# A change to a kernel

A Trainium2 kernel in raw Bass. Each change is traced through the code before it is run; then its result is given, and at the end why.

## The inputs

From the reference program:

~~~python
D_MODEL = 1024
BATCH = 1
SEQ = 256
DEPTH = 2
N_CONV_LAYERS = DEPTH // 2
N_MLA_LAYERS = DEPTH - N_CONV_LAYERS
CONV_WIDTH = 3
V_HEAD_DIM = 128
N_HEADS = D_MODEL // V_HEAD_DIM
QK_NOPE_DIM = 128
QK_ROPE_DIM = 64
KV_LORA_RANK = D_MODEL // 4
Q_LORA_RANK = 3 * D_MODEL // 8
D_FF = -(-8 * D_MODEL // (3 * 256)) * 256
ROPE_THETA = 10000.0
RMS_EPS = 1e-6
Q_BLOCK = 128
DEPTH_2 = 1
EPS = 1e-6
GRID_W = 64
D_MIX = D_MODEL
GLA_HEADS = 4
GLA_DK = 64
GLA_DV = 128
GLA_KEY_WIDTH = GLA_HEADS * GLA_DK
GLA_WIDTH = GLA_HEADS * GLA_DV
GLA_GATE_RANK = 16
GLA_GATE_NORM = 16.0
GLA_CHUNK = 64
ATT_HEADS = 8
ATT_KV_HEADS = 2
ATT_HEAD_DIM = 64
ATT_WIDTH = ATT_HEADS * ATT_HEAD_DIM
ATT_KV_WIDTH = ATT_KV_HEADS * ATT_HEAD_DIM
N_GROUPS = 8
EXPERTS_PER_GROUP = 8
N_EXPERTS = N_GROUPS * EXPERTS_PER_GROUP
TOP_K = 2
D_EXPERT = 512
MOE_BLOCK = 128
D_IN = 2336
_drawn_inputs = setup_inputs
def setup_inputs(seed=0):
    out = dict(first_inputs(seed))
    for name, value in second_inputs(seed + 1).items():
        if name != "x":
            out[name + "_2"] = value
    return out
def setup_inputs(seed=0):
    import zlib
    import numpy as np
    out = dict(_drawn_inputs(seed))
    spreads = {}
    factors = {'conv_ffn_norm_g': 3.571,
     'kv_norm_g': 6.471,
     'kv_latent_norm_g': 5.748,
     'mla_norm_g': 8.0,
     'mla_q_norm_g': 8.0,
     'mla_ffn_norm_g': 3.34,
     'gla_up_fwd_bias_2': 3.766,
     'gla_up_bwd_bias_2': 4.036,
     'gla_out_gain_2': 4.461,
     'q_norm_gain_2': 3.543,
     'k_norm_gain_2': 4.444,
     'att_out_gain_2': 4.831,
     'norm2_gain_2': 2.947,
     'b_group_2': 8.0,
     'b_expert_2': 7.219,
     'final_gain_2': 2.826}
    for name, (base, spread) in spreads.items():
        noise = np.random.default_rng([zlib.crc32(name.encode()), seed]).standard_normal(out[name].shape)
        drawn = base * np.exp(spread * noise) if base else spread * noise
        out[name] = __import__('jax').numpy.asarray(drawn.astype(out[name].dtype))
    for name, factor in factors.items():
        out[name] = (out[name] * factor).astype(out[name].dtype)
    return out
~~~

## The kernel

This version passes the check below. Parts that the changes do not touch are left out, as marked.

~~~python
import concourse.bass as bass
from concourse import mybir
import numpy as np
F32 = mybir.dt.float32
F32R = mybir.dt.float32r
I32 = mybir.dt.int32
U32 = mybir.dt.uint32
ALU = mybir.AluOpType
ACT = mybir.ActivationFunctionType
AX = mybir.AxisListType.X
P = 128
T = 256
TT = T // P
D = 1024
KD = D // P
EPS = 1e-6
DFF = 2816
JC = D // 256
JF = DFF // 256
# ... lines 20 to 32 left out
QUAD = P // CAP
BIG_NEG = -3.0e38
# ... lines 35 to 41 stand in the diff
U_CONV = 0
N_CONV = 4 * JC
U_FFN1 = U_CONV + N_CONV
N_FFN = 3 * JF
U_MLA = U_FFN1 + N_FFN
N_MLA = 14
U_FFN2 = U_MLA + N_MLA
U_WIN = U_FFN2 + N_FFN
N_WIN = 10
U_WOUT = U_WIN + N_WIN
U_MOE = U_WOUT + 4
# ... lines 53 to 55 left out
for _name, _n in (("conv_norm", 8), ("conv_w", 24), ("ffn1_norm", 8), ("kv_norm", 8), ("mla_norm", 8),
                  ("ffn2_norm", 8), ("norm1", 8), ("kv_latent", 2), ("q_norm", 3), ("att_out", 4),
                  ("up_f_bias", 2), ("up_b_bias", 2), ("gla_out", 1), ("final_norm", 8), ("norm2", 8)):
    ROWS[_name] = _at
    _at += _n
NROWS = _at
# ... lines 62 to 68 stand in the diff
NCONST = _at
N_EYE = CONST["iota"][0]
def shape_constants():
    c = np.zeros((P, NCONST), np.float32)
    def put(name, a):
        at, n = CONST[name]
        c[:, at:at + n] = a
    p = np.arange(P)
    put("ident", np.eye(P))
    put("iota", np.arange(64)[None, :] + 0 * p[:, None])
    put("before", p[:, None] < p[None, :])
    put("ones", 1.0)
    tri = np.where(p[None, :] <= p[:, None], 0.0, BIG_NEG)
    put("causal", np.concatenate([tri, np.zeros((P, P)), tri], axis=1))
# ... lines 83 to 89 stand in the diff
        row, col = (t // 64).astype(np.float32), (t % 64).astype(np.float32)
        ang = np.concatenate([row[:, None] * inv, col[:, None] * inv], axis=1).astype(np.float32)
        at = CONST["ax_cos"][0] + 32 * tt
        c[:, at:at + 32] = np.cos(ang)
        at = CONST["ax_sin"][0] + 32 * tt
        c[:, at:at + 32] = np.sin(ang)
    freq = np.float32(10000.0) ** (-np.arange(0, 64, 2, dtype=np.float32) / np.float32(64))
    put("freq", freq[None, :] + 0 * p[:, None])
    put("half", -0.5)
    return c
def program(nc, a, consts_d, out):
    sems, chained = {}, {}
    def s(name):
        name = chained.get(name, name)
        if name not in sems:
            sems[name] = nc.alloc_semaphore(name)
        return sems[name]
    stages = {}
    for kind, runs in (
# ... lines 109 to 122 left out
        base = 0
        for tag, n in runs:
            stages[f"{tag}_{kind}"] = (f"all_{kind}", base)
            base += n
    for sem, runs in (
# ... lines 128 to 130 left out
        base = 0
        for tag, n in runs:
            stages[tag], chained[tag] = (sem, base), sem
            base += n
    def mark(name, n):
        sem, base = stages.get(name, (name, 0))
        return s(sem), base + n
    def sb(name, shape, dt=F32):
# ... lines 139 to 152 stand in the diff
    assert nc.lookup_mloc(wr).addr + 4 * KD * (NG + NE) >= behind + 4 * D
# ... lines 154 to 167 stand in the diff
          for q, name in enumerate(("oT_hi", "oT_lo"))]
    def const(name):
        at, n = CONST[name]
        return cst[:, at:at + n]
    ident = const("ident")
    def col(name, i=0):
        return pcol[:, ROWS[name] + i:ROWS[name] + i + 1]
    def wk(at, n):
        assert at + n <= WORK
        return work[:, at:at + n]
    def bank(b, n=512, at=0):
        return ps[:, b, at:at + n]
    def num(u, i=None):
        return u if i is None else i * RAW + u
    def load(sp, u, unit, i=None):
        src, n = unit
        if u >= RAW:
            sp.wait_ge(s("raw_read"), num(u - RAW + 1, i))
        sp.dma_start(raw[:, u % RAW, 0:n], src).then_inc(s(f"raw_full{u % RAW}"), 16)
    def load_pair(sp, q, unit):
        if q < 2:
# ... lines 189 to 240 stand in the diff
        return pe.matmul(out_ap, stat_lo, mov_hi, start=False, stop=last, skip_group_check=True)
    def keep_busy(pe, n, b):
        for _ in range(n):
            pe.matmul(bank(b), zeros[:, :], zeros[:, None, :].broadcast_to([P, 4, P]), start=True, stop=True, skip_group_check=True)
    def by_channel(pe, u, out_bank, x, i=None, ready=None, halves=False):
        if halves:
            pe.wait_ge(s("first_lo"), 1)
        else:
            unit_ready(pe, u, i)
        hi, lo = weights(u, KD, 256)
        for f in range(2):
            for k in range(KD):
                if halves and f == 0 and k == KD // 2:
                    unit_ready(pe, u, i)
                if ready is not None and f == 0 and k % 2 == 0:
                    pe.wait_ge(*mark(ready, k // 2 + 1))
                last = passes(pe, bank(out_bank, T, f * T), hi[:, k, f * P:(f + 1) * P], lo[:, k, f * P:(f + 1) * P],
                              x[0][:, k, :], x[1][:, k, :], k == 0, k == KD - 1)
        last.then_inc(s("used"), 1)
    def by_token(pe, u, outs, x, chunks, k, c, n, first, last_unit, cols=None, i=None, between=None, ready=None, tiles=range(TT)):
        unit_ready(pe, u, i)
        hi, lo = weights(u, k, c)
        for tt in tiles:
            for part in range(len(outs[tt])):
                for q, ch in enumerate(chunks):
                    if ready is not None and tt == 0 and part == 0 and q % 2 == 0:
                        pe.wait_ge(*mark(ready, ch // 2 + 1))
                    cs = slice(part * n, part * n + n) if cols is None else cols
                    last = passes(pe, outs[tt][part], x[0][:, ch, tt * P:(tt + 1) * P], x[1][:, ch, tt * P:(tt + 1) * P],
                                  hi[:, q, cs], lo[:, q, cs], first and q == 0, last_unit and q == len(chunks) - 1)
                if between is not None and (tt, part) in ((0, 1), (1, 0)):
                    last.then_inc(s("all_acc"), 1)
                    if tt:
                        between()
# ... lines 275 to 280 stand in the diff
            pe.wait_ge(*mark(f"{prev}_h", 3))
        for tt in range(TT):
            for part in range(2):
                pe.matmul(ACC[tt][part][:, 0:P], zeros[:, :], zeros[:, :], start=True, stop=False, skip_group_check=True)
# ... lines 285 to 287 left out
        return a[name][bass.ds(q, 1)].rearrange("a p n -> p (a n)"), a[name].shape[2]
    def conv_unit(kind, j):
# ... lines 290 to 299 stand in the diff
            size[4 * j + q] = UNIT
    for u in range(U_FFN1, U_MLA):
        size[u] = UNIT
    for q, (_, n) in enumerate(mla_units):
        size[U_MLA + q] = n
    for u in range(U_FFN2, U_WIN):
        size[u] = UNIT
    for q, (_, n) in enumerate(win_units):
        size[U_WIN + q] = n
    for q in range(4):
        size[U_WOUT + q] = UNIT
    def ahead_hi(act, u):
        split_hi(act, u + SPLIT, size[u + SPLIT])
    def ahead_lo(dve, u):
        split_lo(dve, u + SPLIT, size[u + SPLIT])
    zeros = sb("zeros", [P, P], F32R)
    sel = sb("sel", [P, TT, P])
# ... lines 317 to 334 left out
        for tt in range(TT):
# ... lines 336 to 339 left out
        pool.tensor_tensor(small[:, 4 + tt:5 + tt], small[:, 2 + tt:3 + tt], const("half")[:, 0:1], ALU.pow).then_inc(s("all_rstd"), 1)
    def norm_pool(pool, tag):
        for tt in range(TT):
# ... lines 343 to 350 left out
        for tt in range(TT):
# ... lines 352 to 354 left out
        for tt in range(TT):
# ... lines 356 to 374 left out
    def add_sums(dve, units_done, prev, split=None):
        for q in range(3):
            if split is not None and q % 2 == 0:
                last = lo_half(dve, split, q // 2)
                if q:
                    last.then_inc(s("raw_read"), 1)
# ... lines 381 to 391 left out
    def both_rstd_pool(pool, tag, at=4):
        pool.wait_ge(*mark(f"{tag}_mean", 1))
        pool.tensor_tensor(small[:, at:at + 2], small[:, 2:4], const("half")[:, 0:1].broadcast_to([P, 2]), ALU.pow).then_inc(s("all_rstd"), 1)
# ... lines 395 to 397 left out
        for tt in range(TT):
# ... lines 399 to 402 left out
        for tt in range(TT):
# ... lines 404 to 410 left out
    def operand_act(act, tag, psum_tag, banks, gain, dst, first=0, at=0, also=None):
        for b, (pb, n) in enumerate(banks):
            act.wait_ge(*mark(psum_tag, at + b + 1))
            if also is not None:
                act.wait_ge(*mark(also, b + 1))
            for q in range(n):
                k = first + 2 * b + q
                last = act.activation(dst[0][:, k, :], bank(pb, T, q * T), ACT.Copy, scale=gain(2 * b + q))
            last.then_inc(s("all_hi"), 1)
    def operand_dve(dve, tag, banks, gain, dst, first=0):
        for b, (pb, n) in enumerate(banks):
            dve.wait_ge(*mark(f"{tag}_hi", b + 1))
            for q in range(n):
                k = first + 2 * b + q
                last = dve.scalar_tensor_tensor(dst[1][:, k, :], bank(pb, T, q * T), gain(2 * b + q),
                                                dst[0][:, k, :].bitcast(F32), ALU.mult, ALU.subtract)
            last.then_inc(s("all_lo"), 1)
    NORM_BANKS = [(0, 2), (1, 2), (2, 2), (3, 2)]
# ... lines 429 to 437 left out
    def parameter_columns(pe, part, b):
# ... lines 439 to 443 left out
        pe.transpose(bank(b, n), work[0:n, ROW_AT + P * part:ROW_AT + P * part + P], ident[0:n, 0:n]).then_inc(s("pcol_T"), 1)
# ... lines 445 to 481 left out
    def conv_act(act):
# ... lines 483 to 488 left out
        for j in range(JC):
            u = conv_first_unit(j)
            def a_hi():
                act.wait_ge(s("cv_y"), 2 * j + 2)
                if j >= 2:
                    act.wait_ge(s("used"), conv_out_unit(j - 2) + 1)
                act.activation(aT_hi[:, j % 2].rearrange("p f t -> p (f t)"), wk(CV + 2048, 512), ACT.Copy)\
                    .then_inc(s("cv_ahi"), 1)
# ... lines 497 to 499 left out
            act.activation(wk(CV, 512), bank(conv_bank(j, 0)), ACT.Copy).then_inc(s("cv_c"), 1)
            ahead_hi(act, u)
            ahead_hi(act, u + 1)
            if j == JC - 1:
                a_hi()
            ahead_hi(act, u + 2)
            if j < JC - 1:
                a_hi()
            if j:
# ... lines 509 to 516 stand in the diff
        dve.tensor_copy(pcol[:, 0:N_FIRST], bank(7, N_FIRST)).then_inc(s("pcol"), 1)
        first_lo(dve)
        dve.wait_ge(s("pcol"), 1)
        operand_dve(dve, "cvx", NORM_BANKS, lambda k: col("conv_norm", k), xT)
        for u in range(1, SPLIT):
            split_lo(dve, u, size[u])
        dve_step(dve, dve.memset(wk(CV + 512, 2 * ZP), 0.0))
        for j in range(JC):
# ... lines 525 to 527 left out
            w = [[col("conv_w", 8 * tap + 2 * j + f) for tap in range(3)] for f in range(2)]
# ... lines 529 to 532 left out
            def a_lo():
                dve.wait_ge(s("cv_ahi"), j + 1)
                dve.tensor_tensor(aT_lo[:, j % 2].rearrange("p f t -> p (f t)"), wk(CV + 2048, 512),
                                  aT_hi[:, j % 2].rearrange("p f t -> p (f t)").bitcast(F32), ALU.subtract)\
                    .then_inc(s("cv_alo"), 1)
# ... lines 538 to 554 left out
            if j == ROWS_AT:
# ... lines 556 to 558 left out
                gain = pcol[:, ROWS["norm1"]:ROWS["norm1"] + KD]
                dve.tensor_tensor(gain, gain, pcol[:, ROWS["final_norm"]:ROWS["final_norm"] + KD], ALU.mult).then_inc(s("norm1_gain"), 1)
            if j == JC - 1:
                a_lo()
            ahead_lo(dve, u + 2)
            if j < JC - 1:
                a_lo()
            if 0 < j < JC - 1:
                ahead_lo(dve, u + 3)
            if j == ROWS_AT:
                rope_tables_dve(dve)
    FG = 4096
    def ffn_pe(pe, n, base):
        t = f"ffn{n}"
        prev, after = (("cv", "mla"), ("mla", "n1"))[n - 1]
        other_rows(pe, prev, t)
        def up(u, parity, i=None, ready=None):
            by_channel(pe, u, 2 * parity, xT, i, ready)
            if ready is not None:
                clear_acc(pe, prev)
                rstd_rows_pe(pe, t, RB_BANK)
            by_channel(pe, u + 1, 2 * parity + 1, xT, i)
            if ready is not None:
                pe.wait_ge(s("rb"), rb_turns[t])
        def down(u, slot_j, jj, i=None, last_block=False):
            pe.wait_ge(s(f"{t}_alo"), jj)
            last = by_token(pe, u, ACC, (aT_hi[:, slot_j], aT_lo[:, slot_j]), [0, 1], 2, D, 512, False, last_block, i=i,
                            between=first_rows(pe, t, after) if last_block else None)
            last.then_inc(s("used"), 1)
        up(base, 0, ready=f"{t}x_lo")
        with pe.Fori(0, (JF - 1) // 2) as i:
# ... lines 590 to 592 left out
        down(base + N_FFN - 1, (JF - 1) % 2, JF, last_block=True)
    def ffn_act(act, n, base, prev, gain):
        t = f"ffn{n}"
        squares_act(act, prev, t, 0)
        operand_act(act, f"{t}x", f"{t}_T", NORM_BANKS, gain, xT)
        squares_act(act, prev, t, 1)
        ahead_hi(act, base - 1)
        def gate(jj):
            act.wait_ge(s(f"{t}_g"), jj)
            act.activation(wk(FG, 512), wk(FG + 1024, 512), ACT.Silu).then_inc(s(f"{t}_silu"), 1)
        def a_hi(slot_j, jj, used, i=None):
            act.wait_ge(s(f"{t}_a"), jj)
            if used is not None:
                act.wait_ge(s("used"), num(used, i))
            act.activation(aT_hi[:, slot_j].rearrange("p f t -> p (f t)"), wk(FG + 512, 512), ACT.Copy)\
                .then_inc(s(f"{t}_ahi"), 1)
        ahead_hi(act, base)
        ahead_hi(act, base + 1)
        gate(1)
        a_hi(0, 1, None)
        with act.Fori(0, (JF - 1) // 2) as i:
            for q in range(2):
                u = base + 2 + 3 * q
                split_hi(act, u + SPLIT, UNIT, i)
                gate(i * 2 + (2 + q))
                a_hi((1 + q) % 2, i * 2 + (2 + q), u, i)
                split_hi(act, u + SPLIT + 1, UNIT, i)
                split_hi(act, u + SPLIT + 2, size[u + SPLIT + 2], i)
    def ffn_dve(dve, n, base, gain, prev):
        t = f"ffn{n}"
        add_sums(dve, base, prev, base + 1)
        operand_dve(dve, f"{t}x", NORM_BANKS, gain, xT)
        both_rstd_dve(dve, t)
        rstd_rows_dve(dve, t, 4)
        ahead_lo(dve, base - 1)
# ... lines 628 to 631 left out
        def gate(u, parity, jj0, i=None):
            dve.wait_ge(s("used"), num(u + 1, i))
            if jj0 is not None:
                dve.wait_ge(s(f"{t}_silu"), jj0)
            dve.tensor_tensor(two(wk(FG + 1024, 512)), two(bank(2 * parity)), rb2(2), ALU.mult).then_inc(s(f"{t}_g"), 1)
        def gated(u, parity, jj, jj0, i=None):
            dve.wait_ge(s("used"), num(u + 2, i))
            if jj0 is not None:
                dve.wait_ge(s(f"{t}_ahi"), jj0)
                dve.wait_ge(s(f"{t}_alo"), jj0)
            dve.tensor_tensor(two(wk(FG + 512, 512)), two(bank(2 * parity + 1)), rb2(2), ALU.mult).then_inc(s(f"{t}_u"), 1)
            dve.wait_ge(s(f"{t}_u"), jj)
            dve.wait_ge(s(f"{t}_silu"), jj)
            dve.tensor_tensor(wk(FG + 512, 512), wk(FG + 512, 512), wk(FG, 512), ALU.mult).then_inc(s(f"{t}_a"), 1)
        def a_lo(slot_j, jj):
            dve.wait_ge(s(f"{t}_ahi"), jj)
            dve.tensor_tensor(aT_lo[:, slot_j].rearrange("p f t -> p (f t)"), wk(FG + 512, 512),
                              aT_hi[:, slot_j].rearrange("p f t -> p (f t)").bitcast(F32), ALU.subtract)\
                .then_inc(s(f"{t}_alo"), 1)
        ahead_lo(dve, base)
        gate(base, 0, None)
        gated(base, 0, 1, None)
        a_lo(0, 1)
        with dve.Fori(0, (JF - 1) // 2) as i:
            for q in range(2):
                u = base + 2 + 3 * q
                split_lo(dve, u + SPLIT - 1, UNIT, i)
                gate(u, (1 + q) % 2, i * 2 + (1 + q), i)
                split_lo(dve, u + SPLIT, UNIT, i)
                gated(u, (1 + q) % 2, i * 2 + (2 + q), i * 2 + (1 + q), i)
                a_lo((1 + q) % 2, i * 2 + (2 + q))
                split_lo(dve, u + SPLIT + 1, UNIT, i)
    def rstd_dve(dve, tag, groups, at, n):
        for first, count, width in groups:
            last = dve.tensor_scalar(small[:, at + first - groups[0][0]:at + first - groups[0][0] + count],
                                     small[:, first:first + count], 1.0 / width, EPS, ALU.mult, ALU.add)
        last.then_inc(s("all_mean"), 1)
# ... lines 669 to 678 left out
    CHL = (xT_hi, xT_lo)
# ... lines 680 to 688 left out
        for tt in range(TT):
# ... lines 690 to 716 left out
    def mla_pe(pe):
        u = U_MLA
        other_rows(pe, "ffn1", "mla")
        for q in range(2):
            by_token(pe, u + q, [[bank(4, QR)], [bank(5, QR)]], xS, range(4 * q, 4 * q + 4), 4, QR, QR,
                     q == 0, q == 1, ready="mlaq_lo").then_inc(s("used"), 1)
        def latents(q):
            by_token(pe, u + 2 + q, [[bank(6, 320)], [bank(7, 320)]], xT, range(4 * q, 4 * q + 4), 4, 320, 320,
                     q == 0, q == 1, ready="mlax_lo").then_inc(s("used"), 1)
# ... lines 726 to 820 left out
        for tt in range(TT):
# ... lines 822 to 829 left out
        for half in range(2):
# ... lines 831 to 853 left out
    def mla_act(act):
# ... lines 855 to 875 left out
        def queries_read(done, first, heads, b):
            act.wait_ge(*done)
            act.activation(wk(QN + T * first, T * heads), ps[:, b:b + heads // 2, :].rearrange("p b n -> p (b n)"), ACT.Copy).then_inc(s("qn_read"), 1)
        def keys_read(q, b):
            act.wait_ge(s("keys"), q + 1)
            act.activation(wk(KN + 1024 * q, 1024), ps[:, b:b + 2, :].rearrange("p b n -> p (b n)"), ACT.Copy).then_inc(s("kn_read"), 1)
        def rotated_read(half):
            act.wait_ge(s("qpe_T"), half + 1)
            act.activation(wk(QPT + 512 * half, 512), bank(half), ACT.Copy).then_inc(s("qpt"), 1)
        def head(t):
# ... lines 886 to 894 left out
            if 1 <= t <= HEADS:
# ... lines 896 to 899 left out
                act.activation(wk(PT + 384 * (v % 2), 384), bank(2, 384), ACT.Copy).then_inc(s("pt_read"), 1)
            if t >= 2:
                v = t - 2
                act.wait_ge(s("att"), v + 1)
                act.activation(xT_hi[:, v, :], bank(3, T, T * (v % 2)), ACT.Copy).then_inc(s("at_hi"), 1)
# ... lines 905 to 908 left out
        act.activation(wk(KPT, T), bank(3, T), ACT.Copy).then_inc(s("kpt"), 1)
# ... lines 910 to 912 left out
        for half in range(2):
# ... lines 914 to 931 left out
    def mla_dve(dve):
# ... lines 933 to 941 left out
        for tt in range(TT):
# ... lines 943 to 950 left out
        for tt in range(TT):
# ... lines 952 to 956 left out
        for tt in range(TT):
# ... lines 958 to 966 left out
        def values_read(unit, q):
            dve.wait_ge(s("used"), unit + 1)
# ... lines 969 to 1020 left out
    GROW = 9216
# ... lines 1022 to 1028 stand in the diff
        for tt in range(TT):
            dve.tensor_tensor(h[:, tt, :], h[:, tt, :], wk(GROW, D), ALU.mult).then_inc(s("gained"), 1)
# ... lines 1031 to 1035 left out
        for tt in range(TT):
            dve.tensor_scalar(h[:, tt, :], h[:, tt, :], small[:, 4 + tt:5 + tt], None, ALU.mult).then_inc(s("normed_h"), 1)
        dve.wait_ge(*mark("n1_rstd", 1))
        dve_step(dve, dve.tensor_tensor(small[:, SCALES:SCALES + 2], small[:, 24:26], small[:, 4:6], ALU.mult))
        rstd_rows_dve(dve, "n1", SCALES)
# ... lines 1041 to 1047 stand in the diff
            act.activation(wk(D * tt, D), h[:, tt, :], ACT.Square, accum_out=small[:, 6 + tt:7 + tt]).then_inc(s("all_ssq"), 1)
    def end1_pool(pool):
        both_rstd_pool(pool, "end1")
        pool.wait_ge(*mark("n1_mean", 1))
        pool.tensor_tensor(small[:, 24:26], small[:, 22:24], const("half")[:, 0:1].broadcast_to([P, 2]), ALU.pow).then_inc(s("all_rstd"), 1)
    GQ, GK, GV, SG, ZT, QK, AV = 2048, 2560, 3072, 4096, 5120, 5632, 6912
# ... lines 1054 to 1062 left out
    REF = (CH // 2 - 1, CH // 2)
    LAST = (CH - 1, 0)
# ... lines 1065 to 1075 stand in the diff
        unit_ready(pe, u + 3)
        hi, lo = weights(u + 3, KD, 160)
# ... lines 1078 to 1093 stand in the diff
        halves(8, 4, 0)
        pe.wait_ge(s("qk"), 1)
# ... lines 1096 to 1101 left out
        for tt in range(TT):
# ... lines 1103 to 1130 left out
        for odd in (1, 0):
# ... lines 1132 to 1146 left out
        for tt in range(TT):
# ... lines 1148 to 1167 left out
        for tt in range(TT):
# ... lines 1169 to 1175 left out
    def win_act(act):
# ... lines 1177 to 1181 left out
        for tt in range(TT):
# ... lines 1183 to 1202 left out
        for tt in range(TT):
# ... lines 1204 to 1209 left out
        act.activation(wk(KT, T), bank(2, T), ACT.Copy).then_inc(s("akt"), 1)
# ... lines 1211 to 1217 left out
        for tt in range(TT):
# ... lines 1219 to 1225 left out
        for at, first, n in parts:
# ... lines 1227 to 1229 left out
        for at, first, n in parts:
# ... lines 1231 to 1237 left out
    def rope_tabs_pool(pool):
        pool.wait_ge(s("rowp"), 16 * 4)
        for kind in range(2):
            even, odd = (rowp[:, 64 * kind:64 * kind + 64].rearrange("p (c e) -> p c e", e=2)[:, :, e] for e in range(2))
# ... lines 1242 to 1256 left out
        for tt in range(TT):
# ... lines 1258 to 1262 left out
        for tt in range(TT):
# ... lines 1264 to 1346 left out
    def gla_states_dve(dve):
# ... lines 1348 to 1351 left out
        for q in range(3):
            for d in range(2):
                n = q + 1 if d == 0 else 2 - q
                m = n - 1 if d == 0 else n + 1
                for r in range(2):
# ... lines 1357 to 1359 left out
                    else:
                        prev = wk(A[(5, 8)[d]] + 256 * (m - 1 if d == 0 else m) + DV * r, DV)
                        at = A[2] + 512 * d + T * r + CH * m + LAST[d]
                        last = dve.scalar_tensor_tensor(dst, prev, work[:, at:at + 1], added(d, m, r), ALU.mult, ALU.add)
# ... lines 1364 to 1366 left out
    def gla_sum_dve(dve):
        dve.wait_ge(*mark("past_read", 1))
        dve.wait_ge(*mark("own", 1))
        for tt in range(TT):
            for par in range(2):
                o = lambda v: v.rearrange("p (r q c) -> p r q c", q=2, c=DV)[:, :, par, :]
# ... lines 1373 to 1381 stand in the diff
    def gqa_pe(pe):
        def scores(t):
            c, par = slot(t)
            rows = slice(64 * par, 64 * par + 64)
            for tt in range(TT):
                last = pe.matmul(bank(t % 2, T, T * tt), xw(QT, 1024)[rows, T * c + P * tt:T * c + P * tt + P],
                                 work[rows, KT:KT + T], start=True, stop=True, skip_group_check=True)
            last.then_inc(s("ascores"), 1)
        def turned(v):
            if v:
                pe.wait_ge(s("apt_read"), v)
            for kk in range(TT):
                for tt in range(TT):
                    last = pe.transpose(bank(P_BANK, P, T * kk + P * tt), xw(PB2 + 512 * (v % 2) + T * tt + P * kk, P), ident)
# ... lines 1396 to 1461 left out
        for tt in range(TT):
# ... lines 1463 to 1465 left out
    def gqa_act(act):
        for t in range(AH + 1):
# ... lines 1468 to 1477 left out
            if t == 4:
                act.wait_ge(*mark("past", 1))
                act.activation(blk(0), ps[:, 6:8, :].rearrange("p b n -> p (b n)"), ACT.Copy).then_inc(s("past_read"), 1)
            if t >= 1:
# ... lines 1482 to 1485 left out
                act.activation(xw(PT2 + 512 * (v % 2), 512), bank(P_BANK), ACT.Copy).then_inc(s("apt_read"), 1)
            if t >= 7:
                pair_hi(act, t - 6)
            if t == 1:
                act.wait_ge(*mark("kl_T", 1))
                act.activation(blk(6), ps[:, 4:6, :].rearrange("p b n -> p (b n)"), ACT.Copy).then_inc(s("klt"), 1)
# ... lines 1492 to 1500 left out
        for tt in range(TT):
# ... lines 1502 to 1504 left out
    def gqa_dve(dve):
# ... lines 1506 to 1519 left out
        def gated(tt):
            dve.wait_ge(*mark("g_rstd", tt + 1))
            for q in range(4 * tt, 4 * tt + 4):
                last = dve.scalar_tensor_tensor(wk(OG + P * q, P), wk(OSUM + P * q, P), small[:, 80 + q:81 + q],
                                                wk(SG + P * q, P), ALU.mult, ALU.mult)
            last.then_inc(s("og"), 1)
# ... lines 1526 to 1549 left out
        for tt in range(TT):
# ... lines 1551 to 1571 left out
        for half, b in enumerate((3, 1)):
# ... lines 1573 to 1622 left out
        for tt in range(TT):
# ... lines 1624 to 1627 left out
        for tt in range(TT):
# ... lines 1629 to 1631 left out
    def router_dve(dve):
        def add_part(q):
# ... lines 1634 to 1636 left out
            else:
                dve.wait_ge(s("used"), U_MOE)
# ... lines 1639 to 1683 left out
        def gates(tt):
# ... lines 1685 to 1687 left out
            dve.tensor_tensor(at(30), at(17), at(16), ALU.subtract).then_inc(s("vdiff"), 1)
# ... lines 1689 to 1703 left out
    def by_tile(at, n=1):
# ... lines 1705 to 1713 left out
        for tt in range(TT):
            last = dve.tensor_scalar(wk(GATE + NE * tt, NE), wk(ONE + 128 * tt, NE), by_tile(36)[:, tt, :], None, ALU.mult)
        dve_step(dve, last)
        for tt in range(TT):
# ... lines 1718 to 1756 left out
    def expert_loop(eng, r, step):
        with eng.Fori(0, LOOPS) as i:
# ... lines 1759 to 1763 left out
    def slot_of(d):
        if place(d) == KEPT:
            return kept_slot[:, :, :]
# ... lines 1767 to 1779 stand in the diff
        return at.rearrange("p (s c) -> p s c", s=2)
    def landed(d):
# ... lines 1782 to 1791 left out
    def moe_sp(sp):
        def first_free(k):
            if k == 0:
                sp.wait_ge(s("raw_read"), U_WOUT)
            elif k == 2:
                sp.wait_ge(*mark("osum", 2))
            elif k in (3, 7):
                sp.wait_ge(s("used"), U_WOUT)
            elif k == 4:
                sp.wait_ge(*mark("on_T", 2))
            else:
                sp.wait_ge(s("used"), U_WOUT + 1 + (1, 5, 8, 6).index(k) if k < 9 else U_MOE)
# ... lines 1804 to 1820 left out
        def one_round(r):
# ... lines 1822 to 1845 left out
            for half, sem in ((0, landed(DOUBLES - 1)), (1, s("moe_last"))):
                sp.dma_start(slot_of(DOUBLES - 1)[:, half, :], a["moe_units"][DOUBLES - 1, :, UNIT * half:UNIT * half + UNIT]).then_inc(sem, 16)
# ... lines 1848 to 1967 left out
    def moe_act(act):
# ... lines 1969 to 1975 left out
        def gu_out(at, d, par):
            act.wait_ge(s("moe_read"), doubles_before(at, d + 2))
            act.activation(wk(GU, BLK), bank(par, BLK), ACT.Copy).then_inc(s("gu_read"), 1)
# ... lines 1979 to 1983 left out
        def y_out(at, d, par, b):
            act.wait_ge(s("moe_read"), doubles_before(at, d + 1))
            act.activation(wk(YS + BLK * par, BLK), bank(b, BLK), ACT.Copy).then_inc(s("y_out"), 1)
# ... lines 1987 to 2012 left out
        def last_out(done):
            act.wait_ge(s("moe_read"), done * DOUBLES)
            act.activation(wk(YS + BLK, BLK), bank(0, BLK), ACT.Copy).then_inc(s("y_out"), 1)
# ... lines 2016 to 2024 left out
        def column(at, e, tt, n=1):
# ... lines 2026 to 2088 left out
    def end_act(act, n):
        act.wait_ge(s("combined"), n + 1)
        for tt in range(TT):
            for part in range(2):
                if (tt, part) != (0, 0):
                    act.wait_ge(s("gained_out"), 1 if tt == 0 else 2)
                act.activation(part_of(wk(SQ[0] + D * tt, D), part), part_sums(tt, part), ACT.Square, scale=1.0 / 32,
                               accum_out=small[:, 2 * part + tt:2 * part + tt + 1]).then_inc(s("all_ssq"), 1)
        act.wait_ge(*mark("end_rstd", TT))
        act.activation(h[:, 1, HALF:D], h[:, 1, HALF:D], ACT.Copy, scale=small[:, 7:8]).then_inc(s("result_act"), 1)
# ... lines 2099 to 2101 left out
        for tt in range(TT):
            pool.wait_ge(*mark("end_mean", tt + 1))
            pool.tensor_tensor(small[:, 6 + tt:7 + tt], small[:, 4 + tt:5 + tt], const("half")[:, 0:1], ALU.pow).then_inc(s("all_rstd"), 1)
    def end_dve(dve, n):
        def gained(part):
            dve.tensor_tensor(part_of(h[:, 1, :], part), part_sums(1, part), part_of(frow[:, :], part), ALU.mult).then_inc(s("gained_out"), 1)
# ... lines 2108 to 2136 left out
    with nc.Block() as block:
        def load_rows(eng, names):
            for name, src in names:
# ... lines 2140 to 2144 left out
                eng.dma_start(work[row:row + v.shape[0], at:at + P], v).then_inc(s("first_params" if first else "params"), 16)
        @block.sync
        def _(sp):
# ... lines 2148 to 2150 left out
            sp.dma_start(raw[:, 0, 0:half], first[:, 0:half]).then_inc(s("first_half"), 16)
            sp.dma_start(raw[:, 0, half:UNIT], first[:, half:UNIT]).then_inc(s("raw_full0"), 16)
# ... lines 2153 to 2212 left out
                pool.tensor_tensor(small[:, N2 + tt:N2 + tt + 1], small[:, N2_MEAN + tt:N2_MEAN + tt + 1], const("half")[:, 0:1], ALU.pow)\
# ... lines 2214 to 2312 left out
~~~

## The check

Each version is built for the chip and then run in the instruction-level simulator with its race detector on. The run must end, and the outputs must be finite and agree with the reference within bounds. A version can fail by a data race, a semaphore race, a deadlock, NaN or inf, wrong values, a read of memory that it has not written, or a refusal by the build. The simulator fills memory that was never written with NaN and refuses most reads of bytes that still belong to an earlier tile.

## Change 1, to the kernel above

~~~diff
--- before.py
+++ after.py
@@ -35,7 +35,8 @@
 UNIT = 2048
 RAW = 6
 SPLIT = 3
-RING = RAW + 2 * SPLIT
+LINE = 16
+SPLIT_W = 2 * UNIT + LINE
 SCRATCH = 2048
 KEPT_AT = SCRATCH + 128
 RING_AT = KEPT_AT + 2 * UNIT * 4
@@ -62,7 +63,7 @@
 CONST = {}
 _at = 0
 for _name, _n in (("ident", 128), ("half", 2), ("iota", 64), ("before", 128), ("ones", 128), ("causal", 384),
-                  ("keep_f", 64), ("keep_b", 64), ("fold", 64), ("ax_cos", 64), ("ax_sin", 64),
+                  ("keep_f", 64), ("keep_b", 64), ("ax_cos", 64), ("ax_sin", 64),
                   ("freq", 32)):
     CONST[_name] = (_at, _n)
     _at += _n
@@ -83,7 +84,6 @@
     s, q = p[:, None] % 64, np.arange(64)[None, :]
     put("keep_f", s <= q)
     put("keep_b", s >= q)
-    put("fold", s == q)
     inv = np.float32(10000.0) ** (-np.arange(0, 32, 2, dtype=np.float32) / np.float32(32))
     for tt in range(TT):
         t = tt * P + p
@@ -139,14 +139,28 @@
         return nc.alloc_sbuf_tensor(name, shape, dt)
     kept_slot = sb("kept_slot", [P, 2, UNIT])
     assert nc.lookup_mloc(kept_slot).addr == KEPT_AT
-    ring = sb("ring", [P, RAW + 2 * SPLIT, UNIT])
-    raw = ring[:, 0:RAW, :]
-    w_split = nc.alloc_sbuf_tensor_at("w_split", [P, SPLIT, 2, UNIT], F32R, offset=RING_AT + RAW * UNIT * 4)
-    assert nc.lookup_mloc(ring).addr == RING_AT
-    w_pair = nc.alloc_sbuf_tensor_at("w_pair", [P, RING, UNIT], F32R, offset=RING_AT)
-    def pair_at(q):
-        return ((U_MOE + 2) % RAW, (U_MOE + 4) % RAW, RAW + 2 * (U_WOUT % SPLIT), RAW + 2 * ((U_WOUT + 1) % SPLIT))[q]
-    x_slots = sb("x_slots", [P, 4, UNIT])
+    raw = sb("raw", [P, RAW, UNIT])
+    split = sb("split", [P, SPLIT * SPLIT_W])
+    split_base = nc.lookup_mloc(split).addr
+    assert nc.lookup_mloc(raw).addr == RING_AT and split_base == RING_AT + 4 * RAW * UNIT
+    w_split = nc.alloc_sbuf_tensor_at("w_split", [P, SPLIT * SPLIT_W], F32R, offset=split_base)
+    w_raw = nc.alloc_sbuf_tensor_at("w_raw", [P, RAW, UNIT], F32R, offset=RING_AT)
+    def slot_start(v, odd):
+        line = (split_base + 4 * v * SPLIT_W) // 64 % 2
+        return v * SPLIT_W + LINE * (line != odd)
+    def part(u, half, at, n):
+        at += slot_start(u % SPLIT, still[u]) + UNIT * half
+        return w_split[:, at:at + n]
+    def whole_slot(v):
+        at = slot_start(v, 0)
+        return split[:, at:at + 2 * UNIT].rearrange("p (u n) -> p u n", u=2)
+    def pair_part(q, half):
+        if q < 2:
+            k = (U_MOE + 2 * (q + 1)) % RAW + half
+            return w_raw[:, k, :], raw[:, k, :]
+        v = (U_WOUT + q - 2) % SPLIT
+        at = slot_start(v, 0) + UNIT * half
+        return w_split[:, at:at + UNIT], split[:, at:at + UNIT]
     cst = sb("cst", [P, NCONST])
     wr = sb("wr", [P, KD, NG + NE])
     behind = -(-(nc.lookup_mloc(cst).addr + 4 * CONST["causal"][0]) // 32) * 32
@@ -154,14 +168,17 @@
     late_consts = nc.alloc_sbuf_tensor_at("late_consts", [P, D], F32, offset=behind)
     pcol = sb("pcol", [P, NROWS])
     h = sb("h", [P, TT, D])
-    at = nc.lookup_mloc(x_slots).addr
-    xT_hi, xT_lo, xS_hi, xS_lo = (nc.alloc_sbuf_tensor_at(name, [P, KD, T], F32R, offset=at + 4 * UNIT * q)
-                                  for q, name in enumerate(("xT_hi", "xT_lo", "xS_hi", "xS_lo")))
-    aT_hi = xS_hi[:, 0:4, :].rearrange("p (s f) t -> p s f t", s=2)
-    aT_lo = xS_lo[:, 0:4, :].rearrange("p (s f) t -> p s f t", s=2)
     small = sb("small", [P, 256])
     WORK = 14336
     work = sb("work", [P, WORK])
+    x_slots = sb("x_slots", [P, 4 * UNIT + LINE])
+    x_at = nc.lookup_mloc(x_slots).addr
+    xS_hi, xS_lo, xT_hi, xT_lo = (nc.alloc_sbuf_tensor_at(name, [P, KD, T], F32R, offset=x_at + 4 * UNIT * q)
+                                  for q, name in enumerate(("xS_hi", "xS_lo", "xT_hi", "xT_lo")))
+    xU_hi, xU_lo = (nc.alloc_sbuf_tensor_at(name, [P, KD, T], F32R, offset=x_at + 4 * (UNIT * q + LINE)) for q, name in ((2, "xU_hi"), (3, "xU_lo")))
+    assert x_at % 128 == 0 and nc.lookup_mloc(work).addr % 128 == 0
+    aT_hi = xS_hi[:, 0:4, :].rearrange("p (s f) t -> p s f t", s=2)
+    aT_lo = xS_lo[:, 0:4, :].rearrange("p (s f) t -> p s f t", s=2)
     ps = nc.alloc_psum_tensor("ps", [P, 8, 512], F32)
     OUT_AT = WORK - 2 * KD * T
     oT = [nc.alloc_sbuf_tensor_at(name, [P, KD, T], F32R, offset=nc.lookup_mloc(work).addr + 4 * (OUT_AT + KD * T * q))
@@ -189,52 +206,49 @@
             sp.wait_ge(s("raw_read"), U_WIN + (6, 8)[q])
         else:
             sp.wait_ge(s("used"), U_WIN + 6 + q)
-        sp.dma_start(ring[:, pair_at(q) + 1, :], unit[0]).then_inc(s(f"raw_full{(U_WOUT + q) % RAW}"), 16)
+        sp.dma_start(pair_part(q, 1)[1], unit[0]).then_inc(s(f"raw_full{(U_WOUT + q) % RAW}"), 16)
     def pair_hi(act, q):
         u = U_WOUT + q
         act.wait_ge(s(f"raw_full{u % RAW}"), 16 * (u // RAW + 1))
-        act.activation(w_pair[:, pair_at(q), :], ring[:, pair_at(q) + 1, :], ACT.Copy).then_inc(s("hi_done"), 1)
+        act.activation(pair_part(q, 0)[0], pair_part(q, 1)[1], ACT.Copy).then_inc(s("hi_done"), 1)
     def pair_lo(dve, q):
         dve.wait_ge(s("hi_done"), U_WOUT + q + 1)
-        dve.tensor_tensor(w_pair[:, pair_at(q) + 1, :], ring[:, pair_at(q) + 1, :], w_pair[:, pair_at(q), :].bitcast(F32), ALU.subtract)\
+        dve.tensor_tensor(pair_part(q, 1)[0], pair_part(q, 1)[1], pair_part(q, 0)[1], ALU.subtract)\
             .then_inc(s("raw_read"), 1)
     def split_hi(act, u, n, i=None):
         rev = u // RAW + 1
         act.wait_ge(s(f"raw_full{u % RAW}"), 16 * rev if i is None else i * 16 + 16 * rev)
         if u >= SPLIT:
             act.wait_ge(s("used"), num(u - SPLIT + 1, i))
-        act.activation(w_split[:, u % SPLIT, 0, 0:n], raw[:, u % RAW, 0:n], ACT.Copy).then_inc(s("hi_done"), 1)
+        act.activation(part(u, 0, 0, n), raw[:, u % RAW, 0:n], ACT.Copy).then_inc(s("hi_done"), 1)
     def split_lo(dve, u, n, i=None):
         dve.wait_ge(s("hi_done"), num(u + 1, i))
-        dve.tensor_tensor(w_split[:, u % SPLIT, 1, 0:n], raw[:, u % RAW, 0:n],
-                          w_split[:, u % SPLIT, 0, 0:n].bitcast(F32), ALU.subtract).then_inc(s("raw_read"), 1)
+        dve.tensor_tensor(part(u, 1, 0, n), raw[:, u % RAW, 0:n], part(u, 0, 0, n).bitcast(F32), ALU.subtract).then_inc(s("raw_read"), 1)
     def lo_half(dve, u, half):
         n = size[u] // 2
-        at = slice(n * half, n * half + n)
+        at = n * half
         dve.wait_ge(s("hi_done"), u + 1)
-        return dve.tensor_tensor(w_split[:, u % SPLIT, 1, at], raw[:, u % RAW, at], w_split[:, u % SPLIT, 0, at].bitcast(F32), ALU.subtract)
+        return dve.tensor_tensor(part(u, 1, at, n), raw[:, u % RAW, at:at + n], part(u, 0, at, n).bitcast(F32), ALU.subtract)
     def first_hi(act):
         half = UNIT // 2
         act.wait_ge(s("first_half"), 16)
-        act.activation(w_split[:, 0, 0, 0:half], raw[:, 0, 0:half], ACT.Copy).then_inc(s("first_hi"), 1)
+        act.activation(part(0, 0, 0, half), raw[:, 0, 0:half], ACT.Copy).then_inc(s("first_hi"), 1)
         act.wait_ge(s("raw_full0"), 16)
-        act.activation(w_split[:, 0, 0, half:UNIT], raw[:, 0, half:UNIT], ACT.Copy).then_inc(s("hi_done"), 1)
+        act.activation(part(0, 0, half, half), raw[:, 0, half:UNIT], ACT.Copy).then_inc(s("hi_done"), 1)
     def first_lo(dve):
         half = UNIT // 2
         dve.wait_ge(s("first_hi"), 1)
-        dve.tensor_tensor(w_split[:, 0, 1, 0:half], raw[:, 0, 0:half], w_split[:, 0, 0, 0:half].bitcast(F32), ALU.subtract)\
+        dve.tensor_tensor(part(0, 1, 0, half), raw[:, 0, 0:half], part(0, 0, 0, half).bitcast(F32), ALU.subtract)\
             .then_inc(s("first_lo"), 1)
         dve.wait_ge(s("hi_done"), 1)
-        dve.tensor_tensor(w_split[:, 0, 1, half:UNIT], raw[:, 0, half:UNIT], w_split[:, 0, 0, half:UNIT].bitcast(F32), ALU.subtract)\
+        dve.tensor_tensor(part(0, 1, half, half), raw[:, 0, half:UNIT], part(0, 0, half, half).bitcast(F32), ALU.subtract)\
             .then_inc(s("raw_read"), 1)
     def unit_ready(pe, u, i=None):
         pe.wait_ge(s("raw_read"), num(u + 1, i))
     def weights(u, k, c):
         if u >= U_WOUT:
-            return tuple(w_pair[:, pair_at(u - U_WOUT) + half, 0:k * c].rearrange("p (k c) -> p k c", k=k) for half in range(2))
-        v = u % SPLIT
-        return (w_split[:, v, 0, 0:k * c].rearrange("p (k c) -> p k c", k=k),
-                w_split[:, v, 1, 0:k * c].rearrange("p (k c) -> p k c", k=k))
+            return tuple(pair_part(u - U_WOUT, half)[0].rearrange("p (k c) -> p k c", k=k) for half in range(2))
+        return tuple(part(u, half, 0, k * c).rearrange("p (k c) -> p k c", k=k) for half in range(2))
     def passes(pe, out_ap, stat_hi, stat_lo, mov_hi, mov_lo, first, last):
         pe.matmul(out_ap, stat_hi, mov_hi, start=first, stop=False, skip_group_check=True)
         pe.matmul(out_ap, stat_hi, mov_lo, start=False, stop=False, skip_group_check=True)
@@ -275,6 +289,7 @@
         return last
     xT = (xT_hi, xT_lo)
     xS = (xS_hi, xS_lo)
+    xU = (xU_hi, xU_lo)
     ACC = [[bank(4), bank(5)], [bank(6), bank(7)]]
     def clear_acc(pe, prev=None):
         if prev is not None:
@@ -290,10 +305,25 @@
         return packed("conv_units", 4 * j + kind)
     def ffn_unit(n, kind, j):
         return packed(f"ffn{n}_units", j * 3 + kind)
+    def conv_out_unit(j):
+        return U_CONV + (4 * j + 6 if j < JC - 1 else N_CONV - 1)
     mla_units = [packed(name, q) for name, qs in (("dq_units", range(2)), ("dkv_units", range(2)), ("uq_first_units", [0]), ("uq_rope_units", [0]),
                                                   ("ukv_units", [0]), ("uq_last_units", range(2)), ("ukv_units", [1]), ("wo_units", range(4))) for q in qs]
     win_units = [packed("win_units", q) for q in range(3)] + [packed("win_gate_units", 0)] + [packed("win_units", q) for q in range(3, 9)]
     wout_units = [packed("wout_units", q) for q in range(4)]
+    still = [0] * U_MOE
+    for u in range(U_CONV, U_MLA):
+        still[u] = 1
+    for u in range(U_FFN2, U_WIN):
+        still[u] = 1
+    for j in range(JC):
+        still[conv_out_unit(j)] = 0
+    for base in (U_FFN1, U_FFN2):
+        still[base + N_FFN - 1] = 0
+        for j in range(1, JF):
+            still[base + 3 * j + 1] = 0
+    for q in (4, 7, 8):
+        still[U_MLA + q] = 1
     size = [0] * U_MOE
     for j in range(JC):
         for q in range(4):
@@ -509,8 +539,6 @@
                 ahead_hi(act, u + 3)
             if j == ROWS_AT:
                 rope_tables_act(act)
-    def conv_out_unit(j):
-        return U_CONV + (4 * j + 6 if j < JC - 1 else N_CONV - 1)
     def conv_dve(dve):
         norm_dve(dve, "cv")
         dve.wait_ge(s("pcol_T"), 1)
@@ -1022,7 +1050,7 @@
     SCALES = 26
     def end1_dve(dve):
         add_sums(dve, U_WIN, "ffn2", U_WIN + 1)
-        operand_dve(dve, "n1x", NORM_BANKS, lambda k: col("norm1", k), xT)
+        operand_dve(dve, "n1x", NORM_BANKS, lambda k: col("norm1", k), xU)
         dve.wait_ge(s("grow"), 16)
         dve.wait_ge(*mark("end1_ssq", 2))
         dve.tensor_scalar(small[:, 2:4], small[:, 0:2], 1.0 / D, EPS, ALU.mult, ALU.add).then_inc(s("all_mean"), 1)
@@ -1041,7 +1069,7 @@
     def end1_act(act):
         squares_act(act, "ffn2", "end1", 0)
         act.wait_ge(s("norm1_gain"), 1)
-        operand_act(act, "n1x", "n1_T", NORM_BANKS, lambda k: col("norm1", k), xT)
+        operand_act(act, "n1x", "n1_T", NORM_BANKS, lambda k: col("norm1", k), xU)
         squares_act(act, "ffn2", "end1", 1)
         for tt in range(TT):
             act.wait_ge(s("gained"), tt + 1)
@@ -1065,11 +1093,11 @@
     def win_pe(pe):
         u = U_WIN
         other_rows(pe, "ffn2", "n1")
-        by_token(pe, u, [[bank(7, 256, 256 * tt)] for tt in range(TT)], xT, range(KD), KD, 256, 256, True, True, ready="n1x_lo")\
+        by_token(pe, u, [[bank(7, 256, 256 * tt)] for tt in range(TT)], xU, range(KD), KD, 256, 256, True, True, ready="n1x_lo")\
             .then_inc(s("used"), 1)
         def halves(unit, b, q):
             outs = [[bank(b + tt, 256, 256 * q)] for tt in range(TT)]
-            by_token(pe, u + unit, outs, xT, range(KD), KD, 256, 256, True, True).then_inc(s("used"), 1)
+            by_token(pe, u + unit, outs, xU, range(KD), KD, 256, 256, True, True).then_inc(s("used"), 1)
         halves(1, 4, 0)
         rstd_rows_pe(pe, "n1", 0)
         halves(2, 4, 1)
@@ -1078,16 +1106,16 @@
         for z in range(2):
             for k in range(KD):
                 last = passes(pe, bank(6, T, T * z), hi[:, k, 16 * z:16 * z + P], lo[:, k, 16 * z:16 * z + P],
-                              xT_hi[:, k, :], xT_lo[:, k, :], k == 0, k == KD - 1)
+                              xU_hi[:, k, :], xU_lo[:, k, :], k == 0, k == KD - 1)
         last.then_inc(s("used"), 1)
-        by_channel(pe, u + 4, 2, xT)
+        by_channel(pe, u + 4, 2, xU)
         pe.wait_ge(*mark("zt", 1))
         for d in range(2):
             for r in range(2):
                 last = pe.matmul(bank(d, T, T * r), up[0:16, d, P * r:P * r + P], work[0:16, ZT + T * d:ZT + T * d + T],
                                  start=True, stop=True, skip_group_check=True)
         last.then_inc(s("logits"), 1)
-        by_channel(pe, u + 5, 3, xT)
+        by_channel(pe, u + 5, 3, xU)
         pe.wait_ge(*mark("qk_read", 1))
         halves(6, 6, 0)
         halves(7, 6, 1)
@@ -1373,9 +1401,9 @@
                 last = dve.tensor_tensor(o(wk(OSUM + 512 * tt, 512)), o(bank(4 + tt)),
                                          wk(A[0] + 512 * par + 256 * tt, 256).rearrange("p (r c) -> p r c", c=DV), ALU.add)
             last.then_inc(s("osum"), 1)
-    QT, KT, PB2, PT2, OA, ON = 4096, ZT, 5120, 6144, 7168, 4096
+    QT, KT, PB2, PT2, OA, ON = 0, ZT, 1024, 2048, 3072, 0
     def xw(at, n):
-        return x_slots[:, :, :].rearrange("p s n -> p (s n)")[:, at:at + n]
+        return x_slots[:, at:at + n]
     def slot(hd):
         return hd % 4, hd // 4
     P_BANK, O_BANK, OG_BANK, ON_BANK = 2, 3, 4, 0
@@ -1767,13 +1795,13 @@
         k = place(d) - (place(d) > KEPT)
         if k in (0, 1, 5):
             at = (U_MOE + 2 * (0, 1, 5).index(k)) % RAW
-            return ring[:, at:at + 2, :]
+            return raw[:, at:at + 2, :]
         if k in (2, 9):
             return wk(0 if k == 2 else OUT_AT, 2 * UNIT).rearrange("p (u n) -> p u n", u=2)
         if k in (3, 4):
-            return x_slots[:, 2:4, :] if k == 4 else x_slots[:, 0:2, :]
-        at = RAW + 2 * ((U_WOUT + 1 + k - 6) % SPLIT)
-        return ring[:, at:at + 2, :]
+            at = 0 if k == 4 else 2 * UNIT
+            return x_slots[:, at:at + 2 * UNIT].rearrange("p (u n) -> p u n", u=2)
+        return whole_slot((U_WOUT + 1 + k - 6) % SPLIT)
     APART_LOADS = 3
     def apart_chunk(k):
         at = (wk(XT2, D), wk(XT2 + D, D), frow[:, :], late_consts[:, :])[k]
~~~

### Trace

1. The diff in order.
- `RING` goes; `LINE = 16` and `SPLIT_W = 4112` arrive. Constant `fold` goes (64 columns of `cst`).
- `ring` becomes `raw` plus `split`. `slot_start`, `part`, `whole_slot` and `pair_part` compute positions; `w_raw` aliases `raw`.
- `x_slots` moves behind `work`, grows by 16 floats, and xS comes before xT. `xU_hi/lo` sit 64 bytes past xT. A modulo-128 assert is added.
- `pair_hi`, `pair_lo`, `split_hi`, `split_lo`, `lo_half`, `first_hi`, `first_lo` and `weights` use the new helpers.
- `still[u]` picks one of two start offsets per unit; `conv_out_unit` moves up.
- `end1_*` and `win_pe` use `xU`. `QT, PB2, PT2, OA, ON` and the MoE slots are renumbered.

2. Space. `split` grows by 3*64 = 192 bytes. `cst` drops from 1186 to 1122 columns, 4744 to 4488 bytes; with a 32-byte pad (the granularity `behind` also uses) that is 4768 to 4512. `x_slots` grows by 64. The net is 192 - 256 + 64 = 0.

3. Does the new assert hold? `raw` is at 2176 + 16384 = 18560 and `split` at 18560 + 49152 = 67712. `split` ends at 117056, `cst` at 121568, `wr` at 123872. `pcol`, 102 columns if the row table starts at 0, ends at 124288; `h` ends at 132480 and `small` at 133504 = 1043*128. `work` then ends at 190848 = 1491*128. With that pad both conditions hold. The older assert needs `wr` to end past `behind + 4096`: about 4512 + 2304 = 6816 bytes against about 1800 + 4096 plus rounding, so it holds. A use of `fold` could only stand in lines left out; no printed line reads it.

4. `slot_start`. 67712/64 = 1058 is even and a slot is 257 lines of 64 bytes, so slot bases have parity 0, 1, 0. Slot 0 starts at float 0 for `odd`=0 and 16 for `odd`=1. Slot 1 starts at 4112+16 for 0 and at 4112 for 1. Slot 2 behaves as slot 0. The end is at most 16 + 4096 = 4112, inside the slot.

5. May a unit at one offset overwrite the preceding unit of its slot at the other? `split_hi` waits for `used >= u - SPLIT + 1`, the completed reads of unit u-3, and the whole old extent is free by then. `act.wait_ge(s("used"), num(u - SPLIT + 1, i))` closes this.

6. The x region. xU_hi occupies floats 4112 to 6160 and xU_lo 6160 to 8208, the exact end of `x_slots`. Writer and reader both changed: `operand_act(... xU)`, `operand_dve(... xU)`, and `win_pe` through `xU`. QT to ON now lie in floats 0 to 4096, the xS half, as their old values did relative to the old order. MoE k=4 had that half and now has `at = 0`; k=3 has the other, and its load waits for `used >= U_WOUT`. No conflict appears.

7. The pair slots. U_WIN = 96, U_WOUT = 106, U_MOE = 110. `pair_part(0)` gives 112 % 6 = 4 and `pair_part(1)` gives 114 % 6 = 0, as the old `pair_at` did. For q = 2, 3 `slot_start(v, 0)` is used by load, hi, lo and `weights` alike.

8. `still` values. For FFN1 base = 16 and N_FFN = 33, so units 16 to 48. All are 1 except `base + 3 * j + 1` for j = 1..10 (20, 23, ..., 47) and `base + N_FFN - 1` = 48. These zeros are the down units. U_MLA = 49 has `still` = 0; only MLA offsets 4, 7 and 8 become 1.

9. Can a unit be written inside a `Fori`, where the offset is fixed when the code is traced? `part(u, ...)` takes `still[u]` with the u of i = 0, while the unit meant is u + 6*i. ACT before the loop does `ahead_hi` for base-1, base and base+1: units 18, 19 and 20 with their own `still`. In the loop, q=0 writes with u = 21, 22, 23 and q=1 with 24, 25, 26.
- i=0: units 21 to 26, their own values.
- i=2: units 33 to 38. `still` of 33 to 38 is 1,1,0,1,1,0; of 21 to 26 it is 1,1,0,1,1,0. Equal.
- i=4, the last of `Fori(0, 5)`: units 45 to 50. The code addresses with 1,1,0,1,1,0; `still[45..50]` is 1,1,0,0,0,0. Units 48 and 49 differ.

10. Is unit 48 read at the other offset? Its hi write is the q=1 line `split_hi(act, u + SPLIT, UNIT, i)` with static u+SPLIT = 24: slot 0, odd=1, hi in floats 16 to 2064. DVE's `split_lo(dve, u + SPLIT, UNIT, i)` also has static 24, so lo goes to 2064 to 4112. The reader stands outside the loop: `down(base + N_FFN - 1, ...)` calls `weights(48)`, with `still[48]` = 0, so hi comes from 0 to 2048 and lo from 2048 to 4096. Every weight is read 16 columns displaced, and the first 16 floats of each half are foreign.

11. Unit 49, the first of `dq_units`, is written with static 25, `still` 1, at the slot 1 base. DVE reaches it with `u + SPLIT + 1` at q=1, i=4, also static 25. `mla_pe` reads it through `weights(49)`, `still` 0, at base + 16. It is displaced too. Unit 50 uses static 26, value 0, and agrees. FFN2 with base 63 repeats this: unit 95 is written as 71 (1) and read as 0; unit 96 is written as 72 (1) and read as 0.

12. Are the foreign bytes unwritten or racing? For unit 48, floats 0 to 15 of slot 0 were last written at offset 0 by a unit with `still` 0 and u % 3 == 0. Conv output unit 15 is such a unit, with size UNIT, so those bytes are finite. Floats 2048 to 2063 hold the new hi tail. For unit 49 (1536 columns) hi reads 16 to 1552 and lo 2064 to 3600 of an area written 0 to 4096; all is fresh. The reads follow `raw_read`, and the next write to each slot waits for `used`. No unwritten read, no race and no stall follows.

13. Size of the error. In the last down block of FFN1, weight column c receives column c-16 of the hi and lo parts, for one of 11 blocks of the sum into `h`. In MLA half the query contraction uses a displaced matrix. This is an ordinary-size error, not rounding, and it repeats at FFN2 and the first window unit.

14. Weighing. Steps 10 and 11 are certain on every schedule, since the addresses are fixed at build. They leave all semaphores and extents legal. The assert in step 3 adds up under 32-byte padding. The forecast is finite outputs that disagree with the reference.

Verdict before the run: it gives wrong values (chance of passing: 4 in 100).

### Result

The version read memory that it had not written, or went out of bounds.

~~~text
RuntimeError: Attempt to read data for sbuf tensor raw (id: 7) accessed memory that's potentially conflicting with
  - w_raw_50 (line 147, 
~~~

## Trying a fix

The message, cut after "(line 147,", refuses a read through `raw` of bytes whose latest writer is the alias `w_raw`. `pair_hi` writes `pair_part(q, 0)[0]`, a `w_raw` view for q < 2. `pair_lo` then reads that half back as `pair_part(q, 0)[1]`, a `raw` view; before the change it read `w_pair[...].bitcast(F32)`. For q = 2, 3 the same line mixes `split` and `w_split`. The repair must read the high half through its writer, which one operand in `pair_lo` does for all four pairs. The offset fault of steps 10 and 11 is separate and hidden by this stop: the loop writes units 48, 49, 95 and 96 at `still` 1. Their entries must say 1, so that reader and writer agree while the loop stays whole.

~~~diff
--- before.py
+++ after.py
@@ -214,5 +214,5 @@
     def pair_lo(dve, q):
         dve.wait_ge(s("hi_done"), U_WOUT + q + 1)
-        dve.tensor_tensor(pair_part(q, 1)[0], pair_part(q, 1)[1], pair_part(q, 0)[1], ALU.subtract)\
+        dve.tensor_tensor(pair_part(q, 1)[0], pair_part(q, 1)[1], pair_part(q, 0)[0].bitcast(F32), ALU.subtract)\
             .then_inc(s("raw_read"), 1)
     def split_hi(act, u, n, i=None):
@@ -320,5 +320,5 @@
         still[conv_out_unit(j)] = 0
     for base in (U_FFN1, U_FFN2):
-        still[base + N_FFN - 1] = 0
+        still[base + N_FFN] = 1
         for j in range(1, JF):
             still[base + 3 * j + 1] = 0
~~~

Each high half is now read through the tensor that wrote it, and the lower half still through the one its DMA wrote. Units 48, 49, 95 and 96 take `still` 1, as static units 24, 25, 71 and 72 do; units 50 and 97 keep 0 on both sides. Every slot extent, semaphore count and space total stays the same. The remaining risk is a later alias read in left-out MoE lines, which the stop would have hidden; a pass is likely. Chance of passing: 87 in 100.

The patched version passed the check.

The pass confirms the two hunks together; neither ran alone, so wrong values from the displaced units are not proven by a run, and the patched version was not run on a chip. The `pair_lo` hunk reads the same bytes under the name that wrote them, so it only satisfies the simulator's ownership check, while the `still` hunk changes addresses and aligns reader with writer. Given up: the `still` 0 chosen for units 48, 49, 95 and 96, which peeling the last `Fori` pass could have kept.

## Why change 1 failed

The deciding rule is the simulator's, as the message shows it: for most reads, bytes last written under one tensor name may not be read under another, even at one address. Before the change, `w_pair[:, pair_at(q), :].bitcast(F32)` kept to the name just written. By the code, a chip would read the same bytes there. The displaced weights are separate and would give wrong values on a chip (not run): an offset fixed at tracing must suit every pass.

The trace in hindsight. Step 7 is true in what it says of addresses but stopped short. It said of q = 2, 3 that `slot_start(v, 0)` is "used by load, hi, lo and `weights` alike", and for q = 0, 1 it compared only slot numbers. That the two members of the tuple returned by `pair_part` are interchangeable was assumed. `return w_raw[:, k, :], raw[:, k, :]`, beside the `pair_lo` hunk that drops `.bitcast(F32)`, showed the new read under another name. Step 12's "No unwritten read" was drawn for the displaced units only. The false statement is step 14's forecast that the run would end with finite outputs: it passed over the pair path.

Steps 9 to 11 recount correctly: at i = 4 static units 24 and 25 stand for 48 and 49. By the code that fault gives wrong numbers without stopping the run, so the ownership refusal comes first. The patched version removes both faults.

To carry over. When a change alters how memory with several tensor names is written or read, list for each read the name under which its bytes were last written, as well as the address. A fault that stops the simulator outranks one that only bends values.
